# A change to a kernel

A Trainium2 kernel in Tile. Each change is traced through the code before it is run; then its result is given, and at the end why.

## The inputs

From the reference program:

~~~python
D_MODEL = 1024
BATCH = 1
SEQ = 512
DEPTH = 2
CTX_LEN = 256
GRID_W = 64
BLOCK_Q = 128
ROPE_THETA = 10000.0
EPS = 1e-6
GROUP_W = D_MODEL // 4
D_MIX = 4 * GROUP_W
POOL_WINDOWS = (2, 4, 8, 16)
POOL_GC = GROUP_W // len(POOL_WINDOWS)
GQA_HEADS = 4
GQA_KV_HEADS = 2
GQA_HD = GROUP_W // GQA_HEADS
HY_ORDER = 2
HY_C = GROUP_W
HY_BANDS = 8
HY_EMB = 1 + 2 * HY_BANDS
HY_FW = 64
HY_DIRS = 2
HY_DECAY_TARGET = 1e-2
HY_FAST_PCT = 0.3
HY_SLOW_PCT = 1.5
MLA_HEADS = 4
MLA_Q_RANK = D_MODEL // 4
MLA_KV_RANK = D_MODEL // 8
MLA_NOPE = GROUP_W // MLA_HEADS
MLA_ROPE = MLA_NOPE // 2
MLA_V = GROUP_W // MLA_HEADS
N_EXPERTS = 16
EC_CAPACITY = 2
EXPERT_FF = D_MODEL // 2
COL_SIZES = (GQA_KV_HEADS * GQA_HD, GQA_KV_HEADS * GQA_HD, MLA_KV_RANK, MLA_ROPE,
             GQA_HEADS * GQA_HD, MLA_Q_RANK, GROUP_W, (HY_ORDER + 1) * HY_C)
COL_SPLITS = tuple(sum(COL_SIZES[:i + 1]) for i in range(len(COL_SIZES) - 1))
IN_COLS = sum(COL_SIZES)
~~~

The reference program's inputs, by name, type and shape:

~~~text
x: float32 [1, 512, 1024]
c: float32 [1, 1024]
ctx: float32 [1, 256, 1024]
c_ctx: float32 [1024]
norm1_g: float32 [2, 1024]
norm2_g: float32 [2, 1024]
w_mod: float32 [2, 1024, 6144]
b_mod: float32 [2, 6144]
w_in: float32 [2, 1024, 1952]
w_out: float32 [2, 1024, 1024]
pool_w: float32 [2, 4, 64, 64]
pool_scale: float32 [2, 256]
gqa_qnorm_g: float32 [2, 64]
gqa_knorm_g: float32 [2, 64]
hy_conv_w: float32 [2, 3, 768]
hy_conv_b: float32 [2, 768]
hy_f_w1: float32 [2, 17, 64]
hy_f_b1: float32 [2, 64]
hy_f_w2: float32 [2, 64, 64]
hy_f_b2: float32 [2, 64]
hy_f_w3: float32 [2, 64, 1024]
hy_freq: float32 [2, 64]
hy_bias: float32 [2, 2, 256]
mla_cq_g: float32 [2, 256]
mla_w_uq: float32 [2, 256, 384]
mla_ckv_g: float32 [2, 128]
mla_w_ukv: float32 [2, 128, 512]
mla_qnorm_g: float32 [2, 96]
mla_knorm_g: float32 [2, 96]
router_w: float32 [2, 1024, 16]
exp_w_gate: float32 [2, 16, 1024, 512]
exp_w_up: float32 [2, 16, 1024, 512]
exp_w_down: float32 [2, 16, 512, 1024]
~~~

## The kernel

This version passes the check below. Parts that the changes do not touch are left out, as marked.

~~~python
import math
from contextlib import ExitStack, contextmanager
from itertools import chain
import numpy as np
import concourse.bass as bass
import concourse.tile as tile
from concourse import mybir
F32 = mybir.dt.float32
F32R = mybir.dt.float32r
U32 = mybir.dt.uint32
AF = mybir.ActivationFunctionType
OP = mybir.AluOpType
AX = mybir.AxisListType
D = 1024
SEQ = 512
CTX = 256
NT = SEQ + CTX
DEPTH = 2
EPS = 1e-6
N_EXP = 16
GRID_W = 64
GROUPS = [[(128, 256), (0, 128)], [(416, 672)], [(256, 416)], [(672, 928)], [(928, 1184)],
          [(1184, 1440)], [(1440, 1696)], [(1696, 1952)]]
GW = [sum(b - a for a, b in g) for g in GROUPS]
PADW = 816
def blocks_(a):
    k, n = a.shape
    return np.ascontiguousarray(a.reshape(k // 128, 128, n).transpose(1, 0, 2).reshape(128, -1)).astype(np.float32)
# ... lines 29 to 37 left out
    def rope(width):
        m = width // 4
        inv = 10000.0 ** (-np.arange(m) / m)
        c, s = np.zeros((SEQ, width)), np.zeros((SEQ, width))
        for h in range(2):
            ang = (pos[h].astype(f32)[:, None] * inv.astype(f32)[None, :]).astype(f32).astype(np.float64)
            o = h * width // 2
            c[:, o:o + m], c[:, o + m:o + 2 * m] = np.cos(ang), np.cos(ang)
            s[:, o:o + m], s[:, o + m:o + 2 * m] = -np.sin(ang), np.sin(ang)
        return [a.reshape(4, 128, width).transpose(1, 0, 2).reshape(128, -1) for a in (c, s)]
# ... lines 48 to 88 left out
SMALL = dict(b_mod=48, norm1_g=8, norm2_g=8, pool_scale=2, conv_w=18, conv_b=6, hy_bias=4, cq_g=2, ckv_g=1)
SMALLW = dict(pool_w=256, w_uq=768, w_ukv=512)
def offsets(d):
    o, r = 0, {}
    for k, n in d.items():
        r[k] = (o, o + n)
        o += n
    return r, o
SO, SN = offsets(SMALL)
WO, WN = offsets(SMALLW)
def layout(a):
# ... lines 100 to 103 left out
    def cols(v):
        return np.asarray(v).reshape(-1, 128).T
# ... lines 106 to 108 left out
    def kblocks(w):
        n = w.shape[-1]
        return np.ascontiguousarray(w.reshape(w.shape[0], 8, 128, n).transpose(0, 2, 1, 3)).reshape(w.shape[0], 128, 8 * n)
# ... lines 112 to 120 left out
    for l in range(2):
# ... lines 122 to 128 left out
        for g in range(4):
            s = (g % 2) * 64
            pw[s:s + 64, g // 2, s:s + 64] = a["pool_w"][l, g]
        router.append(a["router_w"][l].reshape(8, 128, 16).transpose(1, 0, 2).reshape(128, 128))
        smallw.append(np.concatenate([
            pw.reshape(128, 256),
            a["mla_w_uq"][l].reshape(2, 128, 384).transpose(1, 0, 2).reshape(128, 768), a["mla_w_ukv"][l]], axis=1))
        gains.append(np.concatenate([a["gqa_knorm_g"][l], a["gqa_qnorm_g"][l], a["mla_qnorm_g"][l], a["mla_knorm_g"][l]]))
    out["small"] = np.stack(small)
    out["smallw"], out["router"] = np.stack(smallw), np.stack(router)
# ... lines 139 to 148 left out
SLOTS = ([0, 1, 4, 2, 5, 3], 5, 4), ([0, 1, 2, 7, 8, 3, 4, 5, 6], 6, 4)
EARLY = 3, 9
LATE_STEPS = ((1, 0), (1, 2), (2, 0), (2, 2))
SCALE_BY = dict(g="vvpppv", m="vvpvpp")
EVACUATE_BY = dict(g="avaa", m="aaaa")
HYENA_BY = "pvppvvvppp"
class Pipe:
    def __init__(self):
        self.active = []
    def add(self, gen):
        self.active.append(gen)
    def tick(self, n=1):
        for _ in range(n):
            for g in list(self.active):
                if next(g, self) is self:
                    self.active.remove(g)
    def drain(self):
        while self.active:
            self.tick()
class Block:
    RING = 3
    FLIGHT = 3
    def __init__(self, ctx, tc, I, out, dbg=None):
        self.ctx, self.tc, self.nc, self.I, self.out = ctx, tc, tc.nc, I, out
        self.dbg = dbg or {}
        nc = self.nc
        enter = ctx.enter_context
        self.const = enter(tc.tile_pool(name="const", bufs=1))
        self.work = enter(tc.tile_pool(name="work", bufs=2))
        self.ring = enter(tc.tile_pool(name="ring", bufs=self.RING))
        self.ps = enter(tc.tile_pool(name="ps", bufs=1, space=bass.MemoryType.PSUM))
        self.dram = enter(tc.tile_pool(name="dram", bufs=1, space=bass.MemoryType.DRAM))
        self.run()
    def pool(self, name, bufs=1, side=None):
        kw = {"side": side} if side else {}
        return self.tc.tile_pool(name=name, bufs=bufs, reuse_waits="tile", **kw)
    def ps1(self):
        return self.ps.tile([128, 512], F32, name="b1", tag="b1", bufs=4)
    def ps2(self):
        return self.ps.tile([128, 1024], F32, name="b2", tag="b2", bufs=2)
    def dump(self, key, ap, where=None):
        if key in self.dbg:
            o = self.dbg[key]
            self.nc.sync.dma_start(o if where is None else o[where], ap)
    def load(self, src, width=2048, own=None):
        t = self.ring.tile([128, 2048], F32, name="ringt", tag="ringt") if own is None else own
        self.nc.sync.dma_start(t[:, :width], src)
        return t
    @contextmanager
    def in_order(self):
        traced = self.nc.cur_bb.bb.instructions
        n = len(traced)
        yield
        prev = None
        for i in self.nc.cur_bb.bb.instructions[n:]:
            if i.engine == mybir.EngineType.PE:
                if prev:
                    self.tc.add_manual_dep(i, prev, mybir.DependencyInfo(
                        mybir.DependencyClass.NoSync, mybir.DependencyReason.DATA), reason="in order")
                prev = i.name
    def run(self):
        nc, I = self.nc, self.I
        c = self.const
        self.cst = c.tile([128, I["cst"].shape[1]], F32, name="cst")
        nc.sync.dma_start(self.cst, I["cst"])
        self.ident = self.cst[:, 0:128]
        self.sel16 = self.cst[:, 128:144]
# ... lines 216 to 219 left out
        self.ones = c.tile([128, 1], F32, name="ones")
        nc.vector.memset(self.ones, 1.0)
        self.eps = c.tile([128, 1], F32, name="eps")
        nc.vector.memset(self.eps, EPS)
        d = self.dram
        self.xs = [d.tile([n, D], F32, name=f"xs{i}") for i, n in enumerate((SEQ, CTX))]
        self.xh = [d.tile([n, D], F32, name=f"xh{i}") for i, n in enumerate((SEQ, CTX))]
        self.spec = {(l, s): d.tile([2, 128, 2 if s == "l" else 1, 2, 2, 256], F32, name=f"spec{l}{s}")
                     for l in range(2) for s in ("l", "c") if (l, s) != (1, "c")}
        self.sqn = {k: c.tile([128, 4], F32, name=f"sqn{k[0]}{k[1]}") for k in self.spec}
        self.mrow = [d.tile([48, 2, 128], F32, name=f"mrow{l}") for l in range(2)]
        cT = c.tile([128, 8, 2], F32, name="cT")
        nc.sync.dma_start(cT, I["cT"].rearrange("p (k s) -> p k s", s=2))
        tables = self.open_layer(0)
        self.lay0 = self.lay
        self.scT = self.lay.tile([128, 8, 32], F32, name="scT")
        nc.vector.memset(self.scT, 0.0)
        nc.scalar.activation(self.scT[:, :, 0:2], cT, AF.Silu)
        self.small, self.modT = {}, {}
        self.load_small(0)
        npg, self.fcg = self.pool("norm"), self.pool("filtc")
        np_ = npg.__enter__()
        self.fc = self.fcg.__enter__()
        with self.pool("filt", side="right") as p:
            scr = dict(sp=[p.tile([128, 1024], F32, name=f"fsp{i}") for i in range(4)][::-1])
            self.filter_loads(p)
            self.filter_mlp(p, scr["sp"][3][:, :NT])
            p.tile([128, 2048], F32, name="spare")
            for k, w, n in (("od", 512, 2), ("acc", 1024, 1), ("s", 1024, 1)):
                scr[k] = [p.tile([128, w], F32, name=f"f{k}{i}") for i in range(n)]
            self.tabs["l"] = p.tile([128, 2, 2, 2, 256], F32, name="fdftl")
            scr["EO"] = [p.tile([128, 4096], F32, name="fEO")]
            scr["z"] = [self.fws]
            first = []
            for i in range(8):
                own = self.layt[:, 2048 * i - 6144:2048 * i - 4096] if i in (3, 4) else None
                first.append(self.load(I["wmod"][0, i // 2, i % 2], own=own))
                if i == 2:
                    nc.sync.dma_start(self.tabs["l"], I["fdftl"].rearrange("p (x r b f) -> p x r b f", x=2, r=2, b=2))
                if i == 4:
                    rows = self.row_loads(0, np_)
            mod = self.modulation(0, first)
            for _ in range(8):
                next(mod)
            for t, src in tables:
                nc.sync.dma_start(t, src)
            xh = self.norm_rows(np_, rows)
            self.filters(scr, "l")
        self.side = chain(mod, self.modulation(1))
        for l in range(DEPTH):
            npg, xh = self.layer(l, npg, xh) or (None, None)
    def load_small(self, l):
        nc, I, c = self.nc, self.I, self.const
        self.small[l] = c.tile([128, SN], F32, name="small", tag="small", bufs=2)
        nc.gpsimd.dma_start(self.small[l], I["small"][l])
    def open_layer(self, l):
        nc, I = self.nc, self.I
        self.layg = self.pool("lay")
        p = self.lay = self.layg.__enter__()
        n = I["cstl"].shape[1]
        self.layt = p.tile([128, max(n + WN + 320 + 1536, 4096)], F32, name="layt")
        t = self.layt[:, :n]
        tables = [(t, I["cstl"])]
        self.ropeG = [t[:, 256 * i:256 * i + 256].rearrange("p (b d) -> p b d", b=4) for i in range(2)]
        self.ropeM = [t[:, 512 + 128 * i:640 + 128 * i].rearrange("p (b d) -> p b d", b=4) for i in range(2)]
        self.edges = t[:, 768:832].rearrange("p (c e w) -> p c e w", c=2, e=4)
        self.winv = t[:, 832:834]
        self.smw = self.layt[:, n:n + WN]
        tables.append((self.smw, I["smallw"][l]))
        n += WN
        self.gr = self.layt[:, n:n + 320]
        n += 320
        self.tG = self.layt[:, n:n + 1024].rearrange("p (b i r w) -> p b i r w", b=4, i=2, r=2)
        self.tM = self.layt[:, n + 1024:n + 1536].rearrange("p (b i r w) -> p b i r w", b=4, i=2, r=2)
        tables.append((self.gr, I["gains"][l][None, :].to_broadcast([128, 320])))
        self.wr = self.const.tile([128, 128], F32, name="router", tag="router")
        return tables + [(self.wr, I["router"][l])]
    def sm(self, l, k):
        a, b = SO[k]
        return self.small[l][:, a:b]
    def modulation(self, l, first=()):
        nc = self.nc
        if l not in self.small:
            self.load_small(l)
        mod = self.const.tile([128, 96], F32, name="modT", tag="modT", bufs=2)
        self.modT[l] = mod
        bm = self.sm(l, "b_mod")
        for j in range(12):
            pt = self.ps1()
            for kh in range(2):
                w = first.pop(0) if first else self.load(self.I["wmod"][l, j, kh])
                for kk in range(4):
                    nc.tensor.matmul(pt[32 * kk:32 * kk + 32, :], self.scT[:, 4 * kh + kk, :],
                                     w[:, 512 * kk:512 * kk + 512], start=kh == 0, stop=kh == 1,
                                     tile_position=(0, 32 * kk))
            part = self.lay0.tile([128, 512], F32, name="part", tag="part", bufs=1)
            nc.scalar.activation(part, pt, AF.Copy)
            yield
            pm = self.ps1()
            for q in range(4):
                nc.tensor.transpose(pm[:, 128 * q:128 * q + 128], part[:, 128 * q:128 * q + 128], self.ident)
            m = mod[:, 8 * j:8 * j + 8].rearrange("p (q s) -> p q s", s=2)
            nc.vector.tensor_reduce(m, pm.rearrange("p (q k s) -> p q s k", q=4, k=4)[:, :, 0:2], axis=AX.X, op=OP.add)
            nc.vector.tensor_tensor(m, m, bm[:, 4 * j:4 * j + 4][:, :, None].to_broadcast([128, 4, 2]), op=OP.add)
            yield
        pr = self.ps1()
        nc.tensor.transpose(pr[:96, :128], mod, self.ident)
        row = self.lay0.tile([96, 128], F32, name="mrow", tag="mrow", bufs=1)
        nc.vector.tensor_copy(row, pr[:96, :128])
        nc.gpsimd.dma_start(self.mrow[l].rearrange("n s d -> (n s) d"), row)
        self.dump(f"mod{l}", mod)
    def mod_cols(self, l, seg, s):
        return self.modT[l].rearrange("p (g k s) -> p g k s", g=6, s=2)[:, seg, :, s]
    def scale_shift(self, l, which):
        nc = self.nc
        A = self.const.tile([128, 2, 8], F32, name=f"A{which}", tag=f"A{which}", bufs=2)
        B = self.const.tile([128, 2, 8], F32, name=f"B{which}", tag=f"B{which}", bufs=2)
        g = self.sm(l, f"norm{which}_g")
        base = 3 * (which - 1)
        for s in range(2):
            nc.vector.scalar_tensor_tensor(A[:, s], self.mod_cols(l, base + 1, s), 1.0, g, op0=OP.add, op1=OP.mult)
            nc.vector.tensor_copy(B[:, s], self.mod_cols(l, base, s))
        return A, B
    def filter_loads(self, p):
        nc, I = self.nc, self.I
        self.feats = p.tile([17, NT], F32, name="feats")
        nc.scalar.dma_start(self.feats, I["feats"])
        self.fw = p.tile([128, 1283], F32, name="fsm")
# ... lines 348 to 350 left out
        for s, nb, n, b0, p in (("l", 4, SEQ, 0, p), ("c", 2, CTX, 4, self.fc)):
            self.decay[s] = p.tile([128, nb, 256], F32, name="decay" + s)
            nc.scalar.dma_start(self.decay[s], dec[:, b0:b0 + nb])
        t = self.tabs["c"] = self.fc.tile([128, 2, 2, 1, 128], F32, name="fdftc")
        nc.scalar.dma_start(t, I["fdftc"].rearrange("p (x r b f) -> p x r b f", x=2, r=2, b=1))
    def filter_mlp(self, p, k):
        nc, w = self.nc, self.fw
        sc = p.tile([128, 3], F32, name="fsc")
# ... lines 359 to 362 left out
        for st in range(2):
# ... lines 364 to 366 left out
            u = p.tile([128, NT], F32, name="fu", tag="fu")
# ... lines 368 to 370 left out
            h = p.tile([128, NT], F32, name="fh", tag="fh", bufs=2)
            nc.scalar.activation(h, u, AF.Sin, scale=6.283184)
            src, K = h, 128
        t = self.fws = p.tile([128, 512], F32, name="fws")
# ... lines 375 to 378 left out
        H, W = self.fc.tile([128, NT], F32R, name="fhs"), self.fc.tile([128, 1024], F32R, name="fw3")
        Wl = self.fc.tile([64, 1024], F32R, name="fw3l")
# ... lines 381 to 386 left out
        self.hidd = self.dram.tile([64, 1536], F32, name="hidd")
        nc.gpsimd.dma_start(self.hidd[:, 0:512], src[64:128, 0:512])
        nc.gpsimd.dma_start(self.hidd[:, 512:1536], w[64:128, 256:1280])
    def filters(self, scr, s):
        nb, n, o0 = (4, SEQ, 0) if s == "l" else (2, CTX, 512)
        def tile(k):
            if k == "EO":
                return [scr[k][0][:, 1024 * b:1024 * b + 1024] for b in range(nb)]
            t = scr[k].pop(0)
            scr[k].append(t)
            return t[0:1] if k == "z" else t
        for _ in self.filter_spectrum(tile, self.hid[:, o0:o0 + n], self.w3, self.decay[s], self.tabs[s], nb, n,
                                      self.spec[0, s], self.sqn[0, s]):
            pass
# ... lines 401 to 408 left out
        rows = dict(EO=[t[:, 1024 * i:1024 * i + 1024] for t in (e0, e1) for i in range(2)], acc=b[:, :1024],
                    s=b[:, 1024:2048], z=c[0:1, 512:1024])
        turn = dict(od=[b[:, 1024:2048], c[:, 1024:2048]], sp=[a[:, :1024], a[:, 1024:2048], c[:, :1024]])
        def tile(k):
            if k in rows:
                return rows[k]
            t = turn[k].pop(0)
            turn[k].append(t)
            return t
# ... lines 418 to 473 left out
    def layer(self, l, npg, xh):
        nc, I, tc = self.nc, self.I, self.tc
# ... lines 476 to 478 left out
        side = Pipe()
        if not last:
            side.add(self.side)
        otp = [self.pool(f"oT{i}", side="right") for i in range(4)]
        self.oT = [[None] * 8, [None] * 8]
        wid = SEQ if last else NT
        def alloc(i, ks):
            p = otp[i].__enter__()
            for h in range(2):
                t = p.tile([128, len(ks), wid], F32R, name=f"oT{h}")
                for j, k in enumerate(ks):
                    self.oT[h][k] = t[:, j]
        alloc(0, (0, 1))
        gp = otp[1].__enter__()
        self.G = gp.tile([128, 3072], F32, name="rowsG", tag="rowsG").rearrange("p (b w) -> p b w", b=6)
        def mla_out():
            t = gp.tile([128, 3072], F32R, name="oTm", tag="rowsG")
            for j in range(4):
                self.oT[j % 2][6 + j // 2] = t[:, wid * j:wid * j + wid]
        with ExitStack() as rows_stack:
            cvg = self.pool("cv")
            with self.pool("hT", side="right") as hp:
                hT = [hp.tile([128, 8, NT], F32R, name=f"hT{i}") for i in range(2)]
                self.norm1(l, hT, xh, A1, B1)
                if not l:
                    g = self.G.rearrange("p b w -> p (b w)")
                    od = self.fc.tile([128, 512], F32, name="fod")
                    scr = {k: [self.fc.tile([128, w], F32, name="f" + k)] for k, w in (("s", 1024), ("sp", 1024), ("z", 512))}
                    self.filters(dict(scr, od=[od], EO=[g[:, 0:2048]], acc=[g[:, 2048:3072]]), "c")
                    self.fcg.__exit__(None, None, None)
                self.conv_tables(l, last)
                self.gain_tables(l)
                npg.__exit__(None, None, None)
                rows = rows_stack.enter_context(self.pool("rows"))
                self.MQ = rows.tile([128, 6, 384], F32, name="rowsMQ")
                self.MK = rows.tile([128, 6, 384], F32, name="rowsMK")
                self.MV = rows.tile([128, 6, 256], F32, name="rowsMV")
                self.rsq = rows.tile([128, 6, 12], F32, name="rsq")
                self.cv = cvg.__enter__().tile([128, 6, wid], F32, name="cv")
                self.project_in(l, hT, last, side)
            alloc(2, (4, 5))
            alloc(3, (2, 3))
            with self.pool("probs", side="right") as pp:
                ag, hyg, am = self.pool("attG", side="right"), self.pool("hy"), self.pool("attM")
                hy = Pipe()
                for g in self.hyena(l, hyg.__enter__(), last):
                    hy.add(g)
                def hyena_done():
                    hy.drain()
                    for g in (hyg, cvg):
                        g.__exit__(None, None, None)
                    return am.__enter__()
# ... lines 531 to 543 left out
        slots = own + rest if last else rest[:-n4] + own + rest[-n4:]
        rings = dict(ring2=r2p, ringt=self.ring)
        first = {t: r2p.tile([128, 2048], F32, name=t, tag=t) for t in [f"ring2{i}" for i in range(n2)]}
        W, load = self.expert_loads(l, rings, slots, first, n2 if last else self.FLIGHT)
# ... lines 548 to 555 left out
        self.xn = xp.tile([128, nb, D], F32, name="xn")
# ... lines 557 to 566 left out
        for _ in late:
            pass
        for o in [wog] + otp[::-1]:
            o.__exit__(None, None, None)
        r3g, xgg, mg, r4g = [self.pool(n, side="right") for n in ("ring3", "xg", "moe", "ring4")]
        r3, xgp = r3g.__enter__(), xgg.__enter__()
        mp = mg.__enter__()
        xg0 = None
        if not last:
            xg0 = xgp.tile([128, 8, 128], F32, name="xg0", tag="xg0", bufs=2)
            self.gather_rows(self.slot_matrix(rp, sel[0], 0), A2, B2, xg0)
        rpg.__exit__(None, None, None)
        xpg.__exit__(None, None, None)
        rings["ring3"], rings["ring4"] = r3, r4g.__enter__()
        rwg = self.pool("raw", side="right")
        if not last:
            self.rawp = rwg.__enter__()
        self.moe(l, mp, xgp, sel, xg0, A2, B2, last, W, load, len(slots) - early)
        for o in (rkg, r2g, r4g, mg, xgg) if last else (r2g, rwg, r4g, mg, xgg):
            o.__exit__(None, None, None)
        nxt = None
        if not last:
            tables = self.open_layer(l + 1)
            npg = self.pool("norm")
            np_ = npg.__enter__()
            rows = self.row_loads(l + 1, np_)
            for t, src in tables:
                nc.sync.dma_start(t, src)
            nxt = npg, self.norm_rows(np_, rows)
        r3g.__exit__(None, None, None)
        return nxt
    def xsrc(self, l):
        return [self.I["xin"][0:SEQ], self.I["xin"][SEQ:NT]] if l == 0 else self.xs
    def gain_tables(self, l):
        nc, gr = self.nc, self.gr
        for tab, rp, go, w in ((self.tG, self.ropeG, (0, 64), 64), (self.tM, self.ropeM, (128 + 64, 224 + 64), 32)):
            m = w // 4
            for i in range(2):
                g = gr[:, go[i]:go[i] + w]
                nc.gpsimd.tensor_tensor(tab[:, :, i, 0, :], rp[0], g[:, None, :].to_broadcast([128, 4, w]), op=OP.mult)
                for h in range(2):
                    for x in range(2):
                        o, q = 2 * m * h + m * x, 2 * m * h + m * (1 - x)
                        nc.gpsimd.tensor_tensor(tab[:, :, i, 1, o:o + m], rp[1][:, :, o:o + m],
                                                g[:, q:q + m][:, None, :].to_broadcast([128, 4, m]), op=OP.mult)
    def conv_tables(self, l, last):
        nc, c = self.nc, self.lay
        self.cw, self.cb, self.hb = {}, {}, {}
        for s in ("l",) if last else ("l", "c"):
            q = self.sqn[l, s]
            rs = c.tile([128, 4], F32, name="rsn" + s)
            nc.vector.reciprocal(rs, q)
            w = c.tile([128, 3, 6], F32, name="cw" + s)
            b = c.tile([128, 6], F32, name="cb" + s)
            h = c.tile([128, 2, 2], F32, name="hb" + s)
# ... lines 622 to 629 left out
    def split(self, hi, lo, src, eng="act"):
        nc = self.nc
        if eng == "act":
            nc.scalar.activation(hi, src, AF.Copy)
        else:
            nc.vector.tensor_copy(hi, src)
        nc.vector.tensor_tensor(lo, src, hi.bitcast(F32), op=OP.subtract)
    def rstd(self, out, ss, n):
        nc = self.nc
        nc.scalar.activation(out, ss, AF.Sqrt, bias=self.eps, scale=1.0 / n)
        nc.vector.reciprocal(out, out)
    def row_loads(self, l, p):
        rows = []
        for s, nb in ((0, 4), (1, 2)):
            for b in range(nb):
                x = p.tile([128, D], F32, name="xrow", tag="xrow", bufs=6)
                self.nc.sync.dma_start(x, self.xsrc(l)[s][128 * b:128 * b + 128])
                rows.append(x)
        return rows
    def norm_rows(self, p, rows):
        nc, out = self.nc, []
        for s, nb in ((0, 4), (1, 2)):
            for b in range(nb):
                x = rows.pop(0)
                j = p.tile([128, D], F32, name="junk", tag="junk", bufs=1)
                ss = self.work.tile([128, 1], F32, name="ss", tag="ss", bufs=4)
                nc.scalar.activation(j, x, AF.Square, accum_out=ss)
                r = self.work.tile([128, 1], F32, name="rs", tag="rs", bufs=4)
                self.rstd(r, ss, D)
                d = p.tile([128, 128], F32, name="diag", tag="diag", bufs=6)
                nc.vector.tensor_scalar(d, self.ident, r, None, op0=OP.mult)
                out.append((x, d))
        self.npool = p
        return out
    def norm1(self, l, hT, xh, A1, B1):
        nc, p = self.nc, self.npool
        for s, b0, nb in ((0, 0, 4), (1, 4, 2)):
            o = 128 * b0
            w = 128 * nb
            for k in range(8):
                pt = self.ps1()
                for i in range(nb):
                    x, d = xh[b0 + i]
                    nc.tensor.matmul(pt[:, 128 * i:128 * i + 128], x[:, 128 * k:128 * k + 128], d, start=True, stop=True)
                a, b = A1[:, s, k:k + 1], B1[:, s, k:k + 1]
                hi, lo = hT[0][:, k, o:o + w], hT[1][:, k, o:o + w]
                nc.scalar.activation(hi, pt[:, :w], AF.Identity, bias=b, scale=a)
                t = p.tile([128, 512], F32, name="h32", tag="h32", bufs=3)[:, :w]
                if k % 2:
                    nc.vector.tensor_scalar(t, pt[:, :w], a, b, op0=OP.mult, op1=OP.add)
                    nc.gpsimd.tensor_tensor(lo, t, hi.bitcast(F32), op=OP.subtract)
                else:
                    nc.vector.tensor_scalar(t, hi.bitcast(F32), b, None, op0=OP.subtract)
                    nc.vector.scalar_tensor_tensor(lo, pt[:, :w], a, t, op0=OP.mult, op1=OP.subtract)
    def project_in(self, l, hT, last, side):
        nc = self.nc
        wpg, rpg, plg = [self.pool(n, side="right") for n in ("win", "rtmp", "pl")]
        upg = self.pool("up")
        wp, rp = wpg.__enter__(), rpg.__enter__()
        def split_group(g):
            w = self.load(self.I[f"win{g}"][l], 8 * GW[g])
            n = GW[g]
            hi, lo = [], []
            for k in range(8):
                a = wp.tile([128, 256], F32R, name="whi", tag="whi", bufs=8)
                b = wp.tile([128, 256], F32R, name="wlo", tag="wlo", bufs=8)
                self.split(a[:, :n], b[:, :n], w[:, n * k:n * k + n])
                hi.append(a[:, :n])
                lo.append(b[:, :n])
            return hi, lo
        def tok_major(hi, lo, b, n):
            pt = self.ps1()
            t = slice(128 * b, 128 * b + 128)
            for k in range(8):
                nc.tensor.matmul(pt[:, :n], hT[0][:, k, t], hi[k], start=k == 0, stop=False)
                nc.tensor.matmul(pt[:, :n], hT[0][:, k, t], lo[k], start=False, stop=False)
                nc.tensor.matmul(pt[:, :n], hT[1][:, k, t], hi[k], start=False, stop=k == 7)
            return pt
        def col_major(hi, lo, c, ctx):
            pt = self.ps2()
            cs = slice(128 * c, 128 * c + 128)
            for k in range(8):
                for w, h, first, end in ((hi, 0, True, False), (lo, 0, False, False), (hi, 1, False, True)):
                    for a, b in ((0, 512), (512, 768)) if ctx else ((0, 512),):
                        nc.tensor.matmul(pt[:, a:b], w[k][:, cs], hT[h][:, k, a:b],
                                         start=first and k == 0, stop=end and k == 7)
            return pt
# ... lines 717 to 721 left out
        for x, g in enumerate(order):
            hi, lo = w.pop(g)
            todo = qblocks if g == 3 else blocks
            for b in todo:
# ... lines 726 to 730 left out
                else:
                    pt = tok_major(hi, lo, b, n)
                    if g == 2 or g == 3:
                        raw = rp.tile([128, 256], F32, name="raw", tag="raw", bufs=3)
# ... lines 735 to 746 left out
        up = self.up = upg.__enter__().tile([128, 2, PADW], F32, name="up")
# ... lines 748 to 773 left out
    def rope_add(self, p, dst, src, tab, b, heads, m, tag):
        nc = self.nc
        w = 4 * m
        C = tab[0][:, None, :].to_broadcast([128, heads, w])
        t = p.tile([128, heads, w], F32, name="rt" + tag, tag="rt" + tag, bufs=2)
# ... lines 779 to 787 left out
    def gqa_rows(self, l, p, b, has_q):
# ... lines 789 to 791 left out
        X = self.G[:, b, 128:512].rearrange("p (h d) -> p h d", d=64)
        sq = p.tile([128, 6, 64], F32, name="sqg", tag="sqg", bufs=1)
# ... lines 794 to 800 left out
        for i, (h0, h1) in enumerate(((0, 2), (2, 6))):
            if i and not has_q:
                continue
            Y = X[:, h0:h1]
# ... lines 805 to 809 left out
    def low_rank(self, l, p, raw, parts, gain, n):
        nc = self.nc
        st = self.work.tile([128, 2], F32, name="mst", tag="mst", bufs=4)
        jk = p.tile([128, 256], F32, name="mjk", tag="mjk", bufs=1)
# ... lines 814 to 816 left out
        rr = self.work.tile([128, 1], F32, name="mrr", tag="mrr", bufs=4)
        self.rstd(rr, st[:, 0:1], n)
        yield
        pt = self.ps1()
# ... lines 821 to 823 left out
        xT = p.tile([128, 2, 128], F32, name="mxT", tag="mxT", bufs=2)
# ... lines 825 to 828 left out
    def mla_k_rows(self, l, p, b, raw):
# ... lines 830 to 834 left out
        K = self.MK[:, b].rearrange("p (h d) -> p h d", h=4)
# ... lines 836 to 838 left out
        sq = p.tile([128, 4, 96], F32, name="sqm", tag="sqm", bufs=1)
        nc.scalar.activation(sq[:, :, 0:64], K[:, :, 0:64], AF.Square)
        rk = self.work.tile([128, 4], F32, name="mrk", tag="mrk", bufs=2)
# ... lines 842 to 847 left out
        kr = p.tile([128, 1, 32], F32, name="mkr", tag="mkr", bufs=2)
# ... lines 849 to 855 left out
    def mla_q_rows(self, l, p, b, raw):
# ... lines 857 to 862 left out
        Q = self.MQ[:, b].rearrange("p (h d) -> p h d", h=4)
        nc.scalar.activation(self.MQ[:, b], pq[:, :384], AF.Copy, scale=rr)
        sq = p.tile([128, 4, 96], F32, name="sqm", tag="sqm", bufs=1)
# ... lines 866 to 876 left out
        else:
            nc.vector.tensor_tensor(Q, Q, gq[:, None, :].to_broadcast([128, 4, 96]), op=OP.mult)
    def attention(self, l, p, first, hy, hyena_done, mla_out, last, side):
        qn = 4 if last else 6
        ops = {}
# ... lines 882 to 897 left out
        def step(new=None):
            queue.insert(0, new)
            for g in queue:
                if g is not None:
                    next(g, None)
            del queue[2:]
# ... lines 904 to 939 left out
    def attend(self, p, kind, pair, i, ks, qs):
# ... lines 941 to 943 left out
        P = {h: self.probs(p, kind, qs[h], ks[h], i, h % 2, kb)
# ... lines 945 to 957 left out
    def t_raw(self, srcs, w):
        pt = self.ps1()
        for i, s in enumerate(srcs):
            self.nc.tensor.transpose(pt[:w, 128 * i:128 * i + 128], s, self.ident)
        return pt
    def t_pair(self, p, srcs, mode):
        tag, n = ("qop", 1) if mode == "stack" else ("kop", 2)
        out = [[p.tile([128, NT], F32R, name=tag, tag=tag, bufs=4) for _ in range(n)] for h in range(2)]
# ... lines 966 to 980 left out
    def t_in(self, p, srcs, tag):
        out = [p.tile([128, NT], F32R, name=tag, tag=tag, bufs=4) for _ in range(2)]
        for x in range(0, len(srcs), 3):
            part = srcs[x:x + 3]
            pt = self.t_raw(part, 96)
            c = slice(128 * x, 128 * x + 128 * len(part))
            self.split(out[0][:96, c], out[1][:96, c], pt[:96, :128 * len(part)])
            yield
        return out
    def probs(self, p, kind, q, k, i, x, kb):
        nc = self.nc
        k0, n = 128 * kb[0], 128 * len(kb)
        S = self.ps2()
        c = slice(128 * i, 128 * i + 128)
        K = 128 if kind == "g" else 96
# ... lines 996 to 1000 left out
        nm = self.work.tile([128, 1], F32, name="nm", tag="nm", bufs=6)
        nc.vector.tensor_reduce(nm, S[:, :n], axis=AX.X, op=OP.max, negate=True)
        P = p.tile([128, NT], F32, name="P", tag="P", bufs=4)
        sm = self.work.tile([128, 1], F32, name="sm", tag="sm", bufs=6)
# ... lines 1005 to 1014 left out
    def probs_t(self, p, P, nk, kind, h):
        nc = self.nc
        PT = p.tile([128, 6, 128], F32, name="PT", tag="PT", bufs=4)
# ... lines 1018 to 1028 left out
    def hyena(self, l, p, last):
        nc, I = self.nc, self.I
        tabs = {"l": [self.load(I["dftl"][:, 2048 * d:2048 * d + 2048]) for d in range(2)]}
        if not last:
            t = self.load(I["dftc"], 1024)
            tabs["c"] = [t[:, 0:512], t[:, 512:1024]]
        scr = [p.tile([128, 4096], F32, name="hyscr"), self.layt]
        def chain(c):
            for s, nb, n, o0 in (("l", 2, SEQ, 0), ("c", 1, CTX, 512))[:1 if last else 2]:
                tab = [t.rearrange("p (x r b f) -> p x r b f", x=2, r=2, b=nb) for t in tabs[s]]
                yield from self.hyena_chain(scr[c], l, s, nb, n, o0, c, tab)
        return [chain(c) for c in range(2)]
    def hyena_chain(self, scr, l, s, nb, n, o0, c, tab):
# ... lines 1042 to 1045 left out
        F = scr[:, 0:w].rearrange("p (f r t c) -> p f r t c", f=nb, r=2, t=2)
        za, zb = scr[:, w:w + w // 2], scr[:, w + w // 2:2 * w]
        Z = scr[:, 2 * w:3 * w].rearrange("p (r f x c) -> p r f x c", r=2, f=nb, x=2)
        U = scr[:, 2 * w:3 * w].rearrange("p (f x r c) -> p f x r c", f=nb, x=2, r=2)
        Y = scr[:, 3 * w:4 * w].rearrange("p (r f x c) -> p r f x c", r=2, f=nb, x=2)
        Q = [q.rearrange("p (f x c) -> p f x c", f=nb, x=2) for q in (za, zb)]
        A, B = F[:, :, 0], F[:, :, 1]
        H = lambda i: nc.gpsimd if HYENA_BY[i] == "p" else nc.vector
# ... lines 1054 to 1104 left out
    def multipool(self, l, p, last):
        nc = self.nc
        u = self.up
        W = PADW
# ... lines 1109 to 1111 left out
        for c in range(2):
            F = p.tile([128, W], F32, name="pF", tag="pF")
            T = p.tile([128, W], F32, name="pT", tag="pT")
# ... lines 1115 to 1120 left out
            else:
                T2 = p.tile([128, W], F32, name="pT2", tag="pT2")
# ... lines 1123 to 1139 left out
    def project_loads(self, l, wp, xsrc, last):
        nc = self.nc
        ws = [self.load(self.I["wout"][l, g]) for g in range(3)]
        gB = []
        for s in range(1 if last else 2):
            t = wp.tile([128, 8, 128], F32, name=f"gB{s}")
            nc.sync.dma_start(t, self.mrow[l][16:24, s, :][None].to_broadcast([128, 8, 128]))
            gB.append(t.rearrange("p k d -> p (k d)"))
            for b in range(4) if not s else range(2):
                nc.sync.dma_start(self.xn[:, 4 * s + b], xsrc[s][128 * b:128 * b + 128])
        return ws, gB
    def project_out(self, l, wp, rp, xp, ws, gB, last, A2, B2, late):
# ... lines 1152 to 1155 left out
        R = {s: self.route_tables(rp, s, A2, B2) for s in streams}
        self.ss = rp.tile([128, nb, 4], F32, name="ss2")
        self.rs2 = xp.tile([128, nb], F32, name="rs2")
        pipe = Pipe()
        sel = {}
        for g in range(4):
            w = ws[g]
            hi, lo = [], []
            for k in range(8):
                a = wp.tile([128, 256], F32R, name="whi", tag="whi", bufs=nw)
                b = wp.tile([128, 256], F32R, name="wlo", tag="wlo", bufs=nw)
# ... lines 1167 to 1170 left out
            for s in streams:
                for b in range(4 * s, 4 if not s else 6):
# ... lines 1173 to 1178 left out
                    m = wp.tile([128, 256], F32, name="mixed", tag="mixed", bufs=2)
# ... lines 1180 to 1199 left out
    def route_tables(self, p, s, A2, B2):
        nc = self.nc
        wr = self.wr.rearrange("p (k e) -> p k e", k=8)
        wa = p.tile([128, 8, 32], F32, name=f"wa{s}")
# ... lines 1204 to 1208 left out
        rb = p.tile([128, 16], F32, name=f"rb{s}")
        nc.vector.tensor_copy(rb, pb[:, :16])
        lg = p.tile([128, 2, 2, 16], F32, name=f"lg{s}")
        return dict(wa=wa, rb=rb, lg=lg)
    def route_part(self, l, p, s, b, g, R, last):
# ... lines 1214 to 1216 left out
        j = p.tile([128, 256], F32, name="sqj", tag="sqj", bufs=1)
# ... lines 1218 to 1222 left out
        pt = self.ps1()
        for k in range(2):
            nc.tensor.transpose(pt[:, 128 * k:128 * k + 128], x[:, 128 * k:128 * k + 128], self.ident)
        if not i:
            R["xT"] = p.tile([128, 2, 256 if s else 512], F32, name=f"xT{s}", tag=f"xT{s}", bufs=2)
# ... lines 1228 to 1244 left out
        xh = p.tile([128, D], F32, name="xh", tag="xh", bufs=1)
        nc.gpsimd.tensor_scalar(xh, self.xn[:, b], rs, 1.0, op0=OP.mult, op1=OP.mult)
        nc.gpsimd.dma_start(self.xh[s][128 * i:128 * i + 128], xh)
    def route_logits(self, p, s, g, R, last):
# ... lines 1249 to 1263 left out
        part = p.tile([128, 512], F32, name="lpart", tag="lpart", bufs=1)[:, :n]
# ... lines 1265 to 1271 left out
    def route_stream(self, l, p, s, R, sel):
# ... lines 1273 to 1278 left out
        if not s:
            e = self.work.tile([128, 1], F32, name="expw", tag="expw", bufs=1)
# ... lines 1281 to 1286 left out
    def route(self, l, p, s, lg):
# ... lines 1288 to 1290 left out
        L = lg[:, :nj]
# ... lines 1292 to 1295 left out
        if l == DEPTH - 1:
            room = [self.rawp.tile([128, D], F32, name="rank", tag="graw0", bufs=1), 0]
            def tile(n, tag):
                a = room[1]
                room[1] += n
                return room[0][:, a:a + n]
        else:
            def tile(n, tag):
                return p.tile([128, n], F32, name=tag, tag=tag, bufs=1 if tag[:2] == "tk" else 2)
# ... lines 1305 to 1317 left out
        W = [tile(256, f"tk{i}")[:32, :n] for i in range(2)]
# ... lines 1319 to 1344 left out
        ti = self.const.tile([128, 2, 16], F32, name=f"ti{s}", tag=f"ti{s}", bufs=1)
# ... lines 1346 to 1352 left out
        gidx = self.const.tile([128, 8], U32, name=f"gidx{s}", tag=f"gidx{s}", bufs=1)
# ... lines 1354 to 1356 left out
        sidx = self.const.tile([128, 16], U32, name=f"sidx{s}", tag=f"sidx{s}", bufs=1)
        nc.vector.tensor_scalar(sidx, ti[:, 1], float(rep), self.off[:, s:s + 1], op0=OP.mult, op1=OP.add)
        return dict(gate=ti[:, 0], index=ti[:, 1], sidx=sidx, gidx=gidx, cap=cap, rep=rep, s=s)
    def modulate(self, t, pt, s, A2, B2):
        nc = self.nc
        for k in range(8):
            src = pt[:, 128 * k:128 * k + 128]
            if k % 2:
                nc.vector.tensor_scalar(t[:, k], src, A2[:, s, k:k + 1], B2[:, s, k:k + 1], op0=OP.mult, op1=OP.add)
            else:
                nc.scalar.activation(t[:, k], src, AF.Identity, bias=B2[:, s, k:k + 1], scale=A2[:, s, k:k + 1])
    def slot_matrix(self, p, S, g):
        nc = self.nc
        pi = self.ps1()
        for q in range(2):
            e = 2 * g + q
            nc.tensor.matmul(pi[:, 64 * q:64 * q + 64], S["index"][:64, e:e + 1].to_broadcast([64, 128]), self.ident[:64, :64],
                             start=True, stop=True)
        oh = p.tile([128, 512], F32, name="onehot", tag="lpart", bufs=1).rearrange("p (b s) -> p b s", b=4)
        for b in range(4):
            nc.vector.tensor_scalar(oh[:, b], pi[:, :128], self.tok[:, b:b + 1], self.rs2[:, b:b + 1],
                                    op0=OP.is_equal, op1=OP.mult)
        return oh
    def gather_rows(self, oh, A2, B2, t):
        nc = self.nc
        for h in range(2):
            pt = self.ps1()
            for k in range(4):
                for b in range(4):
                    c = 512 * h + 128 * k
                    nc.tensor.matmul(pt[:, 128 * k:128 * k + 128], self.xn[:, b, c:c + 128], oh[:, b], start=b == 0, stop=b == 3)
            for k in range(4):
                u = 4 * h + k
                nc.vector.tensor_scalar(t[:, u], pt[:, 128 * k:128 * k + 128], A2[:, 0, u:u + 1], B2[:, 0, u:u + 1],
                                        op0=OP.mult, op1=OP.add)
    def expert_loads(self, l, rings, slots, first, early):
# ... lines 1393 to 1400 left out
        def load(n):
            for _ in range(n):
                i, (key, src) = next(ahead, (0, (None, None)))
                if key is not None:
                    tag, bufs = slots[place[i]]
                    W[key] = first.pop(tag, None) or rings[tag[:5]].tile([128, 2048], F32, name=tag, tag=tag, bufs=bufs)
                    d = self.nc.sync.dma_start(W[key], src)
                    if i >= early:
                        self.tc.add_manual_dep(d.ins, flight[-self.FLIGHT], mybir.DependencyInfo(
                            mybir.DependencyClass.Sync, mybir.DependencyReason.DATA), reason="few loads in flight")
                    flight.append(d.ins.name)
        return W, load
    def moe(self, l, p, xp, sel, xg0, A2, B2, last, W, load, slots):
# ... lines 1414 to 1418 left out
        G2 = p.tile([128, 4, 128], F32, name="G2")
        for q in range(2):
            nc.gpsimd.dma_start(G2[64 * q:64 * q + 64], self.mrow[l][40 + 4 * q:44 + 4 * q, 0][None].to_broadcast([64, 4, 128]))
        if not last:
            G2c = p.tile([128, 2, 128], F32, name="G2c")
# ... lines 1424 to 1426 left out
        def fetch(S, g):
            s = S["s"]
            raw = raws[s] = (p if s else self.rawp).tile([128, D], F32, name=f"graw{s}", tag=f"graw{s}", bufs=1)
            nc.gpsimd.indirect_dma_start(out=raw, out_offset=None, in_=self.xh[s],
                                         in_offset=bass.IndirectOffsetOnAxis(ap=S["gidx"][:, g:g + 1], axis=0))
        def gather(S, g):
            s = S["s"]
            raw = raws.pop(s)
            pt = self.ps2()
            for k in range(8):
                nc.tensor.transpose(pt[:, 128 * k:128 * k + 128], raw[:, 128 * k:128 * k + 128], self.ident)
            t = (p if s else xp).tile([128, 8, 128], F32, name=f"xg{s}", tag=f"xg{s}", bufs=2)
            self.modulate(t, pt, s, A2, B2)
            xg[s, g] = t
            if g + 1 < N_EXP // S["rep"]:
                fetch(S, g + 1)
        def scatter(S, e, py, n, gain, dst):
            y = p.tile([128, n], F32, name=f"y{S['s']}", tag=f"y{S['s']}", bufs=nb)
            nc.vector.scalar_tensor_tensor(y, py[:, :n], S["gate"][:, e:e + 1], gain.rearrange("p k d -> p (k d)"),
                                           op0=OP.mult, op1=OP.mult)
            nc.gpsimd.indirect_dma_start(
                out=dst.rearrange("t (h d) -> (t h) d", h=D // n),
                out_offset=bass.IndirectOffsetOnAxis(ap=S["sidx"][:, e:e + 1], axis=0), in_=y, in_offset=None,
                compute_op=OP.add)
        def glu(pa, n, tag):
            sg = p.tile([64, n], F32, name="sg" + tag, tag="sg" + tag, bufs=nb)
            nc.scalar.activation(sg[:, :n], pa[0:64, :n], AF.Silu)
            nc.vector.tensor_tensor(sg[:, :n], pa[64:128, :n], sg[:, :n], op=OP.mult)
            return sg[:, :n]
        def expert(e):
            wg, wu, wd = [[W.pop((e, m, i)) for i in range(2)] for m in "gud"]
            X = xg[0, e // 2]
# ... lines 1459 to 1491 left out
            hT = p.tile([128, nh, 64], F32, name="hTm", tag="hTm", bufs=nb)
# ... lines 1493 to 1527 left out
def body(tc, I, out, dbg=None):
    with ExitStack() as ctx:
        Block(ctx, tc, I, out, dbg)
def kernel(**inputs):
    import concourse.bacc as bacc
    from concourse.bass_utils import run_bass_kernel_spmd
    arrays = layout(inputs)
    nc = bacc.Bacc("TRN2", target_bir_lowering=False, num_devices=1)
    I = {k: nc.dram_tensor(k, v.shape, mybir.dt.from_np(v.dtype), kind="ExternalInput").ap() for k, v in arrays.items()}
    out = nc.dram_tensor("out_0_dram", (SEQ, D), F32, kind="ExternalOutput").ap()
    with tile.TileContext(nc, schedule_with_timeline_sim=True) as tc:
        body(tc, I, out)
    r = run_bass_kernel_spmd(nc, [arrays], core_ids=[0])
    return r.results[0]["out_0_dram"].reshape(1, SEQ, D)
~~~

## The check

Each version is built for the chip and then run in the instruction-level simulator with its race detector on. The run must end, and the outputs must be finite and agree with the reference within bounds. A version can fail by a data race, a semaphore race, a deadlock, NaN or inf, wrong values, a read of memory that it has not written, or a refusal by the build. The simulator fills memory that was never written with NaN and refuses most reads of bytes that still belong to an earlier tile. Tile gives a tile its slot at its first write; tiles of one tag take their slots in the order in which the code first writes them, while other ready work may be reordered; a deadlock over slots is found when the kernel is built.

## Change 1, to the kernel above

~~~diff
--- before.py
+++ after.py
@@ -148,6 +148,7 @@
     return {k: np.ascontiguousarray(v) for k, v in out.items()}
 SLOTS = ([0, 1, 4, 2, 5, 3], 5, 4), ([0, 1, 2, 7, 8, 3, 4, 5, 6], 6, 4)
 EARLY = 3, 9
+SPLIT = 6
 LATE_STEPS = ((1, 0), (1, 2), (2, 0), (2, 2))
 SCALE_BY = dict(g="vvpppv", m="vvpvpp")
 EVACUATE_BY = dict(g="avaa", m="aaaa")
@@ -228,7 +229,7 @@
                      for l in range(2) for s in ("l", "c") if (l, s) != (1, "c")}
         self.sqn = {k: c.tile([128, 4], F32, name=f"sqn{k[0]}{k[1]}") for k in self.spec}
         self.mrow = [d.tile([48, 2, 128], F32, name=f"mrow{l}") for l in range(2)]
-        cT = c.tile([128, 8, 2], F32, name="cT")
+        cT = self.cT = c.tile([128, 8, 2], F32, name="cT")
         nc.sync.dma_start(cT, I["cT"].rearrange("p (k s) -> p k s", s=2))
         tables = self.open_layer(0)
         self.lay0 = self.lay
@@ -265,7 +266,7 @@
                 nc.sync.dma_start(t, src)
             xh = self.norm_rows(np_, rows)
             self.filters(scr, "l")
-        self.side = chain(mod, self.modulation(1))
+        self.side = chain(mod, self.modulation(1, j1=SPLIT))
         for l in range(DEPTH):
             npg, xh = self.layer(l, npg, xh) or (None, None)
     def load_small(self, l):
@@ -297,22 +298,25 @@
     def sm(self, l, k):
         a, b = SO[k]
         return self.small[l][:, a:b]
-    def modulation(self, l, first=()):
+    def modulation(self, l, first=(), j0=0, j1=12, p=None, scT=None):
         nc = self.nc
         if l not in self.small:
             self.load_small(l)
-        mod = self.const.tile([128, 96], F32, name="modT", tag="modT", bufs=2)
-        self.modT[l] = mod
+        if not j0:
+            self.modT[l] = self.const.tile([128, 96], F32, name="modT", tag="modT", bufs=2)
+        mod = self.modT[l]
         bm = self.sm(l, "b_mod")
-        for j in range(12):
+        p, scT = p or self.lay0, self.scT if scT is None else scT
+        for j in range(j0, j1):
             pt = self.ps1()
             for kh in range(2):
                 w = first.pop(0) if first else self.load(self.I["wmod"][l, j, kh])
+                w = w() if callable(w) else w
                 for kk in range(4):
-                    nc.tensor.matmul(pt[32 * kk:32 * kk + 32, :], self.scT[:, 4 * kh + kk, :],
+                    nc.tensor.matmul(pt[32 * kk:32 * kk + 32, :], scT[:, 4 * kh + kk, :],
                                      w[:, 512 * kk:512 * kk + 512], start=kh == 0, stop=kh == 1,
                                      tile_position=(0, 32 * kk))
-            part = self.lay0.tile([128, 512], F32, name="part", tag="part", bufs=1)
+            part = p.tile([128, 512], F32, name="part", tag="part", bufs=1)
             nc.scalar.activation(part, pt, AF.Copy)
             yield
             pm = self.ps1()
@@ -322,9 +326,11 @@
             nc.vector.tensor_reduce(m, pm.rearrange("p (q k s) -> p q s k", q=4, k=4)[:, :, 0:2], axis=AX.X, op=OP.add)
             nc.vector.tensor_tensor(m, m, bm[:, 4 * j:4 * j + 4][:, :, None].to_broadcast([128, 4, 2]), op=OP.add)
             yield
+        if j1 < 12:
+            return
         pr = self.ps1()
         nc.tensor.transpose(pr[:96, :128], mod, self.ident)
-        row = self.lay0.tile([96, 128], F32, name="mrow", tag="mrow", bufs=1)
+        row = p.tile([96, 128], F32, name="mrow", tag="mrow", bufs=1)
         nc.vector.tensor_copy(row, pr[:96, :128])
         nc.gpsimd.dma_start(self.mrow[l].rearrange("n s d -> (n s) d"), row)
         self.dump(f"mod{l}", mod)
@@ -500,6 +506,9 @@
             with self.pool("hT", side="right") as hp:
                 hT = [hp.tile([128, 8, NT], F32R, name=f"hT{i}") for i in range(2)]
                 self.norm1(l, hT, xh, A1, B1)
+                if l:
+                    self.between.__exit__(None, None, None)
+                    self.late_mod[2].__exit__(None, None, None)
                 if not l:
                     g = self.G.rearrange("p b w -> p (b w)")
                     od = self.fc.tile([128, 512], F32, name="fod")
@@ -587,12 +596,45 @@
         nxt = None
         if not last:
             tables = self.open_layer(l + 1)
-            npg = self.pool("norm")
+            npg, wmg = self.pool("norm"), self.pool("wm")
             np_ = npg.__enter__()
-            rows = self.row_loads(l + 1, np_)
+            scT = np_.tile([128, 8, 32], F32, name="scT1")
+            nc.gpsimd.memset(scT, 0.0)
+            nc.scalar.activation(scT[:, :, 0:2], self.cT, AF.Silu)
+            slots = [("wm", 3)] * 12
+            slots[3] = slots[4] = ("ringt", self.RING)
+            wm, todo = wmg.__enter__(), [(j, h) for j in range(SPLIT, 12) for h in range(2)]
+            ready = []
+            def fetch(n=1):
+                for _ in range(n):
+                    if todo:
+                        j, h = todo.pop(0)
+                        tag, bufs = slots.pop(0)
+                        w = (wm if tag == "wm" else self.ring).tile([128, 2048], F32, name=tag, tag=tag, bufs=bufs)
+                        nc.sync.dma_start(w, I["wmod"][l + 1, j, h])
+                        ready.append(w)
+            def take():
+                if not ready:
+                    fetch()
+                return ready.pop(0)
+            self.win0 = self.load(I["win2"][l + 1], 8 * GW[2])
+            fetch(5)
+            mod = self.modulation(l + 1, [take] * 12, SPLIT, 12, np_, scT)
             for t, src in tables:
                 nc.sync.dma_start(t, src)
+            self.between = self.in_order()
+            self.between.__enter__()
+            next(mod)
+            fetch(2)
+            next(mod)
+            next(mod)
+            fetch(1)
+            rows = self.row_loads(l + 1, np_)
+            next(mod)
+            next(mod)
             nxt = npg, self.norm_rows(np_, rows)
+            next(mod)
+            self.late_mod = mod, fetch, wmg
         r3g.__exit__(None, None, None)
         return nxt
     def xsrc(self, l):
@@ -667,6 +709,10 @@
             o = 128 * b0
             w = 128 * nb
             for k in range(8):
+                if l and (k in (1, 2, 4, 5) if not s else k in (1, 2)):
+                    if k in (1, 4):
+                        self.late_mod[1](2)
+                    next(self.late_mod[0], None)
                 pt = self.ps1()
                 for i in range(nb):
                     x, d = xh[b0 + i]
@@ -687,7 +733,7 @@
         upg = self.pool("up")
         wp, rp = wpg.__enter__(), rpg.__enter__()
         def split_group(g):
-            w = self.load(self.I[f"win{g}"][l], 8 * GW[g])
+            w = self.win0 if l and g == 2 else self.load(self.I[f"win{g}"][l], 8 * GW[g])
             n = GW[g]
             hi, lo = [], []
             for k in range(8):
~~~

### Trace

1. The diff, hunk by hunk.
   - `SPLIT = 6` is a new constant.
   - `self.cT` keeps the const tile `cT` under an attribute.
   - `self.side` now runs `modulation(1, j1=SPLIT)`, columns j = 0..5 only.
   - `modulation` gains `j0, j1, p, scT`. It creates `modT` only for j0 = 0, accepts callables in `first`, takes `part` and `mrow` from `p`, and returns before the tail when `j1 < 12`.
   - `layer` closes `self.between` and the pool `wm` after `norm1` when l = 1.
   - The end of layer 0 adds the pool `wm` (tag `wm`, 3 slots of 8 KiB), `scT1`, `fetch`/`take`, `self.win0`, a second generator for j = 6..11, and explicit `next(mod)` calls inside `in_order`.
   - `norm1` adds `next` and fetch calls at certain k.
   - `split_group` uses `self.win0` for group 2 of layer 1.

2. Columns written by the first part. `m = mod[:, 8 * j:8 * j + 8]`, so j = 0..5 writes columns 0..47. `mod_cols` views 96 columns as g=6, k=8, s=2, which is 16 columns a segment, so segments 0..2 are ready. `scale_shift(l, 1)` reads segments 0 and 1, columns 0..31. `scale_shift(l, 2)` reads segments 3 and 4, columns 48..79, made by j = 6..9. The line that calls it is left out. Layer 0 has only j = 0..3 advanced before `self.side` is built, so its own second call has to come after the side work. The first part closes for segments 0 and 1; nothing printed shows an early read of the others.

3. The new `scT1`. `nc.gpsimd.memset(scT, 0.0)` writes all 256 floats in SBUF, then the Silu activation writes `[:, :, 0:2]` from `self.cT`, a const tile with one buffer that stays alive. The GpSimd operand is in SBUF, which is legal. The stationary operand `scT[:, 4 * kh + kk, :]` is fully written. Closed by those two lines.

4. Weight slots. `slots` has 12 entries, with indices 3 and 4 in `ringt`. Name the loads w0..w11, two per j. `fetch(5)` fills w0, w1, w2 in `wm` and w3, w4 in `ringt`; with `win0` that takes three of three ring slots. The first `next(mod)` runs the j=6 matmuls on w0 and w1. `fetch(2)` writes w5 and w6 into the slots of w0 and w1, whose readers are already traced. The third `next` uses w2 and w3; `fetch(1)` writes w7 over w2.

5. Do the fetches in `norm1` close a cycle? At s=0, k=1, `self.late_mod[1](2)` loads w8 over w5 (read by j=8, already traced) and w9 over w6 (read by j=9, traced just after). The j=9 matmuls need w6 and w7, which precede w9 on the SP queue, so they do not depend on w9 and its wait is met. At k=4, w10 goes over w7 (read by j=9) and w11 over w8 (read by j=10 h=0, traced next). The j=10 matmuls need w8 and w9, both earlier on the queue. At s=1, k=1 `todo` is empty and `fetch` does nothing. The ready list never runs short: 5, 3, 5, 3, 4, 2, 4, 2, 4, 2, 0. No cycle appears. The `in_order` edges follow trace order on PE, and every PE operand is loaded by an earlier-traced DMA, so they add none.

6. `win0`: the loaded width is `8 * GW[2]` = 8 × 160 = 1280, inside 2048, and `split_group` slices n = 160 for each k up to 1280. It is consumed in layer 1's `project_in`. The order list there is left out, but later ring loads can use the two slots freed by j=7 and j=8. No failure is shown.

7. PSUM in the new matmuls: four column tiles write `pt[32 * kk:32 * kk + 32]` of one `b1` bank, each in its own quadrant, with start at kh=0. The Trainium skill's PSUM page gives the zero region as bank × quadrants written, so the four starts do not clear each other. The accumulation is sound.

8. Pools. `norm` is entered and then `wm`; `wm` is left after `norm1`, and `npg` after `gain_tables`, so the left side unwinds in order. `wm` adds 24 KiB while `norm` is alive. The total cannot be formed from the printed lines.

9. How often is the second generator advanced? Each j yields twice: after `part` and after the bias add. For j = 6..11 that is 12 yields, and the tail after `if j1 < 12: return` starts only on a thirteenth `next`. Layer 0's end has: one after `between.__enter__`, two after `fetch(2)`, two after `row_loads`, one after `norm_rows`. That is 6, ending at the second yield of j=8.

10. In `norm1` with l = 1: s=0 advances at k = 1, 2, 4, 5, giving j=9 first half, j=9 second, j=10 first, j=10 second. s=1 advances at k = 1, 2, giving j=11 first half and second half. That is 6 more and a total of 12. The last `next` returns at the yield after the bias add of j=11.

11. Does anything else advance it? `self.late_mod` is a new name, used in `layer` only as `self.late_mod[2].__exit__` and in `norm1` as shown, so left-out lines, unchanged by the diff, cannot name it. The side pipe does not hold it: `if not last: side.add(self.side)`, and of layer 1's modulation `self.side` holds only the first part, which returns early at `j1 < 12`. The default in `next(self.late_mod[0], None)` matters only for a thirteenth call, which never comes.

12. Consequence. For l = 1 the tail `nc.tensor.transpose(pr[:96, :128], mod, self.ident)` and `nc.gpsimd.dma_start(self.mrow[l]..., row)` are never traced. That DMA is the only printed writer of `self.mrow[1]`; layer 0's tail writes `mrow[0]`. Readers remain: `project_loads` does `nc.sync.dma_start(t, self.mrow[l][16:24, s, :]...)` for `gB0`, and `moe` loads `G2` from `self.mrow[l][40 + 4 * q:...]`. Both run for l = 1 and read a DRAM tile with no write at all.

13. Correction to the weight of step 2: all 96 columns of `modT` are written, since j=11 finishes its second half. Only the row form in DRAM is missing, so A and B of layer 1 are right and the first bad access is the `gB0` load.

14. Ranking. The missing write to `mrow[1]` is certain on every schedule, as it follows from a count of Python calls. The unformed space total is only possible. The forecast is a read of never-written memory at layer 1's `gB0` load; if that read were let through, NaN would spread from it.

Verdict before the run: it reads memory that it has not written, or goes out of bounds (chance of passing: 3 in 100).

### Result

The version produced NaN or inf.

~~~text
NonfiniteError: mrow1_86 has 131072 nan elements, 100%
~~~

## Trying a fix

Steps 9, 10 and 12 of the trace found this fault. The NaN tile `mrow1_86` is `self.mrow[1]`, unwritten after twelve advances. The 131072 elements are 128 × 8 × 128, the broadcast `gB0` read. One more advance, before `between` and the pools close, supplies the write.

~~~diff
--- before.py
+++ after.py
@@ -508,4 +508,6 @@
                 self.norm1(l, hT, xh, A1, B1)
                 if l:
+                    for _ in self.late_mod[0]:
+                        pass
                     self.between.__exit__(None, None, None)
                     self.late_mod[2].__exit__(None, None, None)
~~~

Exhausting the generator after `norm1` runs its tail once all 96 columns are written, so `mrow[1]` is filled before `gB0` and `G2` read it. The `norm` pool is still open there. The tail adds one PSUM tile and a `[96, 128]` SBUF tile of 512 bytes a partition. The remaining risks are the unformed space total and a fault hidden behind the NaN stop; both look small, since the run already reached the layer 1 load. Chance of passing: 88 in 100.

The patched version passed the check.

The pass confirms that one more advance supplies the missing write and that the added tail's tiles fit this build; the patched version was not run on a chip. The patch cures the fault. It gives up no hunk of the change: the loop adds the generator's own last stage, still inside `in_order`.

## Why change 1 failed

The rule comes from the code: a generator's code after its last yield runs only on one more advance. Before the change, `chain(mod, self.modulation(1))` had no early return, so draining that chain also ran the tail that writes `mrow1`. A chip would be harmed too: by the code, `gB0` and `G2` would hold whatever the DRAM held.

The trace in hindsight. The forecast named the right fault and the right reader; the run reported it as NaN in `mrow1`, not under the verdict's heading of a read of unwritten memory. Steps 9, 10 and 12 decided it. One reason in step 5 is too wide: not every PE operand is loaded by a DMA, since `scT`, `part` and the `diag` tiles are written by compute engines. Those writes are also traced before their readers, so its conclusion stands.

The result settles the slot-cycle doubt of step 5 and the space doubt of step 8 for this build, since the kernel was built and simulated; the patched version settles them with the tail's tiles included. Step 13's "A and B of layer 1 are right" rested on an unprinted call of `scale_shift(l, 2)`; the patched version supports it, as it completes `modT` no earlier. Step 6 left the order list of `project_in` unseen. No second fault showed.

To carry over. When a generator that was drained is instead advanced by a fixed number of `next` calls, count its yields against the calls and check whether code after the last yield writes anything that is read later. Here the final DMA needed a thirteenth advance after twelve yields.
